# A change to a kernel

A Trainium2 kernel in raw Bass. Each change is traced through the code before it is run; then its result is given, and at the end why.

## The inputs

From the reference program:

~~~python
D_MODEL = 1024
BATCH = 1
SEQ = 2048
DEPTH = 1
D_MIX = D_MODEL
D_MLSTM = D_MIX // 2
N_MLSTM_HEADS = 4
MLSTM_HEAD_DIM = D_MLSTM // N_MLSTM_HEADS
D_CONV = D_MIX - D_MLSTM
CONV_WIDTH = 3
CHUNK = 64
FORGET_BIAS_LO = 3.0
FORGET_BIAS_HI = 6.0
N_GROUPS = 4
EXPERTS_PER_GROUP = 8
N_EXPERTS = N_GROUPS * EXPERTS_PER_GROUP
TOP_K = 2
D_FF_EXPERT = D_MODEL // 2
MOE_BLOCK = 128
RMS_EPS = 1e-6
F_OFF = 4 * D_MLSTM + N_MLSTM_HEADS
D_PROJ = 4 * D_MLSTM + 2 * N_MLSTM_HEADS + 3 * D_CONV
SPLIT_POINTS = (
    D_MLSTM,
    2 * D_MLSTM,
    3 * D_MLSTM,
    4 * D_MLSTM,
    4 * D_MLSTM + N_MLSTM_HEADS,
    4 * D_MLSTM + 2 * N_MLSTM_HEADS,
    4 * D_MLSTM + 2 * N_MLSTM_HEADS + D_CONV,
    4 * D_MLSTM + 2 * N_MLSTM_HEADS + 2 * D_CONV,
)
kernel_name = "hymba_mlstm_shortconv_hmoe_block"
_drawn_inputs = setup_inputs
def setup_inputs(seed: int = 0) -> dict:
    key = jax.random.key(seed)
    ks = jax.random.split(key, 16)
    nrm = jax.random.normal
    x = nrm(ks[0], (BATCH, SEQ, D_MODEL), jnp.float32)
    norm_mix = 1.0 + 0.02 * nrm(ks[1], (DEPTH, D_MODEL), jnp.float32)
    w_in = nrm(ks[2], (DEPTH, D_MODEL, D_PROJ), jnp.float32) * (D_MODEL ** -0.5)
    b_in = 0.01 * nrm(ks[3], (DEPTH, D_PROJ), jnp.float32)
    b_in = b_in.at[:, F_OFF:F_OFF + N_MLSTM_HEADS].add(
        jnp.linspace(FORGET_BIAS_LO, FORGET_BIAS_HI, N_MLSTM_HEADS, dtype=jnp.float32))
    conv_w = nrm(ks[4], (DEPTH, CONV_WIDTH, D_CONV), jnp.float32) * (CONV_WIDTH ** -0.5)
    w_out = nrm(ks[5], (DEPTH, D_MIX, D_MODEL), jnp.float32) * (D_MIX ** -0.5)
    norm_ffn = 1.0 + 0.02 * nrm(ks[6], (DEPTH, D_MODEL), jnp.float32)
    w_group = nrm(ks[7], (DEPTH, D_MODEL, N_GROUPS), jnp.float32) * (D_MODEL ** -0.5)
    b_group = 0.01 * nrm(ks[8], (DEPTH, N_GROUPS), jnp.float32)
    w_expert = nrm(ks[9], (DEPTH, D_MODEL, N_EXPERTS), jnp.float32) * (D_MODEL ** -0.5)
    b_expert = 0.01 * nrm(ks[10], (DEPTH, N_EXPERTS), jnp.float32)
    w_gate = nrm(ks[11], (DEPTH, N_EXPERTS, D_MODEL, D_FF_EXPERT), jnp.float32) * (D_MODEL ** -0.5)
    w_up = nrm(ks[12], (DEPTH, N_EXPERTS, D_MODEL, D_FF_EXPERT), jnp.float32) * (D_MODEL ** -0.5)
    w_down = nrm(ks[13], (DEPTH, N_EXPERTS, D_FF_EXPERT, D_MODEL), jnp.float32) * (D_FF_EXPERT ** -0.5)
    norm_final = 1.0 + 0.02 * nrm(ks[14], (D_MODEL,), jnp.float32)
    return {
        'x': x, 'norm_mix': norm_mix, 'w_in': w_in, 'b_in': b_in, 'conv_w': conv_w,
        'w_out': w_out, 'norm_ffn': norm_ffn, 'w_group': w_group, 'b_group': b_group,
        'w_expert': w_expert, 'b_expert': b_expert, 'w_gate': w_gate, 'w_up': w_up,
        'w_down': w_down, 'norm_final': norm_final,
    }
def setup_inputs(seed=0):
    import zlib
    import numpy as np
    out = dict(_drawn_inputs(seed))
    spreads = {}
    factors = {'b_group': 6.146, 'b_expert': 4.629, 'norm_final': 8.26, 'norm_ffn': 2.729}
    for name, (base, spread) in spreads.items():
        noise = np.random.default_rng([zlib.crc32(name.encode()), seed]).standard_normal(out[name].shape)
        drawn = base * np.exp(spread * noise) if base else spread * noise
        out[name] = jnp.asarray(drawn.astype(out[name].dtype))
    for name, factor in factors.items():
        out[name] = (out[name] * factor).astype(out[name].dtype)
    return out
~~~

## The kernel

This version passes the check below. Parts that the changes do not touch are left out, as marked.

~~~python
import math
from contextlib import ExitStack
import concourse.bass as bass
from concourse import mybir
P = 128
F32 = mybir.dt.float32
I32 = mybir.dt.int32
ALU = mybir.AluOpType
ACT = mybir.ActivationFunctionType
AX = mybir.AxisListType
H = 4
CW = 3
NG, EG = 4, 8
CAP = 160
EPS = 1e-6
NEG = -1e30
def build(nc, x, xT_d, w_slots, channel_d, bias_d, w_out, w_router, late_d, gfin_d, w_gu, w_dn, out):
    _, S, D = x.shape
    NE, FF = w_gu.shape[0], w_dn.shape[1] * 256
    DM = D // 2
    DH = DM // H
    KT = D // P
    NTILE = S // P
    CT = 4
    TB = CT * P
    NB = S // TB
# ... lines 27 to 30 left out
    WC = 256
    WG = WC + 2 * H
# ... lines 33 to 39 left out
    R1 = CAP - P
    TQ = P // R1
    TC = D // TQ
    NR = NG + NE
# ... lines 44 to 47 left out
    hn2_d = nc.dram_tensor("hn2_rows", (S, D), F32, kind="Internal").ap()
# ... lines 49 to 53 left out
    with ExitStack() as ctx:
        sems = {}
        def S_(name):
            if name not in sems:
                sems[name] = ctx.enter_context(nc.semaphore(name))
            return sems[name]
        def sb(name, shape, dt=F32):
            return ctx.enter_context(nc.sbuf_tensor(name, shape, dt))
        PROJ = ctx.enter_context(nc.psum_tensor("ps_proj", [P, 2, 512], F32))
        SC = ctx.enter_context(nc.psum_tensor("ps_scores", [P, 512], F32))
        RB = ctx.enter_context(nc.psum_tensor("ps_rows", [P, 512], F32))
        NUM = ctx.enter_context(nc.psum_tensor("ps_num", [P, 2, 512], F32))
        STA = ctx.enter_context(nc.psum_tensor("ps_state", [P, 2, 512], F32))
# ... lines 67 to 78 left out
        gffn, brt = late[:, 0:D], late[:, D:D + NR]
        wrt = sb("wrt", [P, KT, NR])
# ... lines 81 to 84 left out
        ones = sb("ones", [P, P])
        cmask = sb("cmask", [H, TB])
        ww = [sb(f"ww{i}", [P, KT * WG]) for i in range(2)]
# ... lines 88 to 91 left out
        st2 = sb("st2", [P, 2, 2])
        hnT = sb("hnT", [P, KT, TB])
# ... lines 94 to 100 left out
        uu = sb("uu", [P, MT, TB + 2])
        zz = sb("zz", [P, TB])
        rdiag = zz[:].rearrange("p (t c) -> p t c", c=P)
        yT = sb("yT", [P, KT, TB])
# ... lines 105 to 115 left out
        xres = [sb(f"xres{i}", [P, D]) for i in range(2)]
        x2_pair = sb("x2", [P, 2, D])
        x2 = [x2_pair[:, i, :] for i in range(2)]
        hn2 = [sb(f"hn2_{i}", [P, D]) for i in range(2)]
        rows = [buf[0:H, j * TB:(j + 1) * TB] for buf in (*x2, *hn2) for j in range(2)]
# ... lines 121 to 126 stand in the diff
        wdh = [og[:].rearrange("p t c -> p (t c)"), vx[:].rearrange("p t h e -> p (t h e)")[:, 0:2 * D]]
        wd = [wdh[f // 2][:, (f % 2) * D:(f % 2 + 1) * D] for f in range(FT)]
        assert D == 2 * FF and FT == 4
# ... lines 130 to 135 left out
        idx_x2, idx_out = [sb(f"idx_{i}", [P, NE], I32) for i in ("x2", "out")]
        idx4_x2, idx4_out = [sb(f"idx4_{i}", [P, NE], I32) for i in ("x2", "out")]
# ... lines 138 to 141 left out
        SLOTS = P + TQ * R1
# ... lines 143 to 148 left out
        before = sb("before", [P, CT + 1, NE])
        tab = sb("tab", [2 * NE, CAP])
        tab4 = sb("tab4", [2 * NE, P])
# ... lines 152 to 211 left out
        KH, TH = KT // 2, TB // 2
        SPLIT = ["q", "q", "k", "k", "cc", "cx", "cb", "cc", "cx", "cb"]
        NS, RUN = len(SPLIT), 4
# ... lines 215 to 230 left out
        RQ = len(rounds)
# ... lines 232 to 263 left out
        xraw = wo[:].rearrange("p k n -> p (k n)")[:, 0:KT * TB].rearrange("p (k t) -> p k t", t=TB)
        FIRST_BANK = [PROJ[:, 0, :], PROJ[:, 1, :], NUM[:, 0, :], NUM[:, 1, :],
                      STA[:, 0, :], STA[:, 1, :], PROJ[:, 0, :], PROJ[:, 1, :]]
        XRAW_LOADED = ["xraw_loaded0", "xT_loaded0", "xraw_loaded1", "xT_loaded1"]
# ... lines 268 to 272 left out
        def wsum(s, i, first=False):
            at = 4 if s == 0 and not first else s % 2 if s < RUN else 2 + s % 2
# ... lines 275 to 285 left out
        def out_read(b, p, name):
            return b * NOR + p * len(OUT_READS) + out_read_no[name]
# ... lines 288 to 335 left out
        def own_instruction(eng):
            eng.sem_inc(S_("waits_done"), 1)
        block = ctx.enter_context(nc.Block())
        @block.sync
        def _(sp):
            def load_x(b, t):
                row = (b * CT + t) * P
                if not isinstance(b, int):
                    row = nc.s_assert_within(row, TB, S - P)
                sp.dma_start(xin[t][:], xd[bass.ds(row, P)]).then_inc(S_(f"x_loaded{t}"), 16)
            def load_xT(b, half):
                col = b * TB
                if not isinstance(b, int):
                    col = nc.s_assert_within(col, TB, S - TB)
                src = xT_d[4 * half * P:4 * (half + 1) * P, bass.ds(col, TB)]
                sp.dma_start(hnT[:, 4 * half:4 * half + 4, :], src.rearrange("(k p) t -> p k t", p=P)
                             ).then_inc(S_(f"xT_loaded{half}"), 16)
            def load_xres(b, t):
                sp.dma_start(xres[t % 2][:], xd[bass.ds((b * CT + t) * P, P)]).then_inc(
                    S_(f"xres_loaded{t % 2}"), 16)
            def load_w(n):
                w = KT * (WG if n == OG else WC)
                sp.dma_start(ww[n % 2][:, 0:w], w_slots[n, :, 0:w]).then_inc(S_(f"w_loaded{n % 2}"), 16)
            def load_xraw(j):
# ... lines 360 to 382 stand in the diff
            load_x(0, 2)
            load_x(0, 3)
            load_w(5)
            sp.dma_start(bias[:], bias_d.partition_broadcast(P)).then_inc(S_("biases_loaded"), 16)
            with sp.Fori(0, NB) as b:
                with sp.If(b < 1):
                    for n in range(4):
# ... lines 390 to 394 left out
                        if n == 1:
# ... lines 396 to 400 left out
                            sp.dma_start(wrt[:], w_router.rearrange("p (k n) -> p k n", k=KT)
# ... lines 402 to 442 left out
                sp.dma_start(vflat[:, 0:KH * 512], wt_d[2]).then_inc(S_("w_out_sum_loaded4"), 16)
# ... lines 444 to 456 left out
                for t in range(2, CT):
                    sp.wait_ge(S_("out_read"), out_read(b, 0, "c11"))
                    own_instruction(sp)
                    sp.wait_ge(S_("residual_added"), b * 6 + (1 if t == 2 else 3))
# ... lines 461 to 481 left out
            sp.wait_ge(S_("logits_emptied"), NTILE)
# ... lines 483 to 499 left out
        def _(pe):
# ... lines 501 to 508 left out
            def round_(b, r):
                bank, parts, _ = rounds[r]
                if r < 2:
                    if b > 0:
                        pe.wait_ge(S_("out_read"), out_read(b - 1, 1, ("c11", "c12")[r]))
                    else:
                        pe.wait_ge(S_("bank_emptied"), 3 + r)
                elif RQ <= r < RQ + 2:
                    pe.wait_ge(S_("v_read"), v_read(b, ("c11", "c12")[r - RQ]))
# ... lines 518 to 521 left out
            def part(b, s, i, place, new):
# ... lines 523 to 535 left out
                for k in range(KH):
                    if s == 0 and i in (1, 2):
                        pe.wait_ge(S_("hnT_ready"), b * KT + KH * (i - 1) + k + 1)
# ... lines 539 to 541 left out
            def out_part(b, p, i, place, new):
# ... lines 543 to 547 left out
                if p == 1 and i in (1, 7, 6, 5):
                    pe.wait_ge(S_("out_read"), out_read(b, 0, {1: "c11", 7: "u3", 6: "c12", 5: "c21"}[i]))
                if i in (2, 3, 4):
                    pe.wait_ge(S_("out_read"), out_read(b, p, {2: "p1", 3: "u2", 4: "u4"}[i]))
# ... lines 552 to 576 left out
            def v_part(b, i):
# ... lines 578 to 585 left out
                if i in (2, 3, 4):
                    pe.wait_ge(S_("v_read"), v_read(b, {2: "p1", 3: "u2", 4: "c22"}[i]))
                x_ = {1: hnT[:, 0:KH, 0:TH], 2: hnT[:, KH:KT, 0:TH], 3: hnT[:, KH:KT, TH:TB],
                      4: xsum[3], 5: xsum[0], 6: xsum[1], 7: xsum[2]}[i]
                w_ = v_place(i).rearrange("p (k c) -> p k c", c=WC)
                for m in range(2):
                    for k in range(KH):
                        mm = pe.matmul(V_BANK[i][:, m * WC:(m + 1) * WC], x_[:, k, m * P:(m + 1) * P], w_[:, k, :],
                                       start=(i not in (2, 4) and m == 0 and k == 0), stop=(k == KH - 1),
                                       skip_group_check=True)
                mm.then_inc(S_("v_part_done"), 1)
            def norm_rows(b):
                pe.wait_ge(S_("rdiag_ready"), b + 1)
                pe.matmul(RB[:], ones[:], zz[:], start=True, stop=True
                          ).then_inc(S_("norm_rows_done"), 1)
            pe.sem_inc(S_("hn2T_done"), 2)
            pe.sem_inc(S_("logits_done"), 1)
            def first_gates():
                for k in range(KT):
# ... lines 605 to 612 stand in the diff
                        mm = pe.matmul(FIRST_BANK[t][:, 0:WC], xraw[:, k, t * P:(t + 1) * P], slot_weights(4, k, 0, WC),
                                       start=(k == 0), stop=(k == KT - 1))
                        if k == KT - 1:
                            mm.then_inc(S_("proj_done"), 1)
                w_here(0, 5)
                for t in range(CT):
                    if t >= 2:
                        pe.wait_ge(S_("bank_emptied"), t - 1)
                    for k in range(KT):
                        mm = pe.matmul(FIRST_BANK[CT + t][:, 0:WG], xraw[:, k, t * P:(t + 1) * P],
                                       slot_weights(5, k, 0, WG), start=(k == 0), stop=(k == KT - 1))
                    mm.then_inc(S_("proj_done"), 1)
# ... lines 625 to 635 stand in the diff
                for half in range(2):
                    for i in range(4):
# ... lines 638 to 649 stand in the diff
                pe.wait_ge(S_("mask_ready"), r)
                pe.matmul(SC[:, 0:CT * NE], upper[:], picks[:, 384:384 + CT * NE], start=True, stop=False)
                pe.matmul(SC[:, 0:CT * NE], ones[:], before[:, 0:CT].rearrange("p t e -> p (t e)"), start=False,
                          stop=True).then_inc(S_("ranks_done"), 1)
            def route_table(r):
                pe.wait_ge(S_("hot_ready"), r)
                for i in range(JT):
                    mm = pe.matmul(RB[0:2 * NE, 0:CAP], tok_w[:, i * 2 * NE:(i + 1) * 2 * NE],
                                   hot[i // CT][:, i % CT, :], start=(i == 0), stop=(i == JT - 1))
                mm.then_inc(S_("table_done"), 1)
            def half_ranks(i):
                pe.wait_ge(S_("mask_ready"), NB + i)
                pe.matmul(RB[:, 0:TL * NE], upper[:], picks[:, 384:384 + TL * NE], start=True, stop=False)
                pe.matmul(RB[:, 0:TL * NE], ones[:], before[:, i * TL:(i + 1) * TL].rearrange("p t e -> p (t e)"),
# ... lines 664 to 675 left out
            for b in range(NB):
# ... lines 677 to 695 left out
                pe.wait_ge(S_("table_added"), b)
# ... lines 697 to 719 left out
                for c in range(CT):
# ... lines 721 to 742 left out
                    if c == 0:
                        pe.wait_ge(S_("hn2T_ready"), b * 2 * CT)
# ... lines 745 to 769 left out
                for p in range(2):
                    if p == 1 and b < NB - 1:
                        norm_rows(b + 1)
                    for i, bank, new in OUT_PARTS:
                        out_part(b, p, i, OUT_BANK[bank], new)
                        if p == 1 and i == 1:
                            router_turn(b, 0)
                        if p == 1 and i == 7:
                            router_logits(b * CT, 0)
                        if p == 1 and i == 6:
                            router_turn(b, 1)
                        if p == 1 and i == 2:
# ... lines 782 to 790 stand in the diff
            pe.matmul(SC[:, 2 * NE:4 * NE], tab4[:], ident[0:2 * NE, 0:2 * NE], start=False, stop=False,
                      skip_group_check=True)
            half_table(0)
            half_ranks(1)
            pe.wait_ge(S_("logits_emptied"), NTILE)
            pe.matmul(STA[:, 0, 0:NE], ones[:], before[:, CT, :], start=True, stop=True)
            half_table(1).then_inc(S_("table_turned"), 1)
            GU = [PROJ[:, 0, :], PROJ[:, 1, :], SC[:], RB[:]]
            YM = [STA[:, 1, :], NUM[:, 0, :]]
            YT = NUM[:, 1, 0:TC]
            def x_transposes(k, emptied_items):
# ... lines 802 to 808 left out
                if kind(k) == "S":
# ... lines 810 to 832 left out
            def down(k, turned):
                small = kind(k) == "S"
                for half in range(2):
                    if half == 1:
                        pe.wait_ge(S_("xT_ready"), parts_before(turned))
# ... lines 838 to 862 left out
            with pe.Fori(0, OVG) as g:
                with pe.If(g * OVS < n):
# ... lines 865 to 870 left out
        def _(act):
# ... lines 872 to 874 left out
                    act.activation(xin[t][:], xin[t][:], ACT.Square, accum_out=ssx[:, 0, t:t + 1]
                                   ).then_inc(S_("ss_ready"), 1)
# ... lines 877 to 886 stand in the diff
                ex = picks[:, 0:(NG + 1) * tiles]
                act.wait_ge(S_("route_exp_in"), r)
                act.activation(ex, ex, ACT.Exp).then_inc(S_("route_exp"), 1)
            with act.Fori(0, NB) as b:
                with act.If(b > 0):
                    router_act(b * CT - 1)
                    route_exp(b, CT)
                def exp_o(s):
                    for t in range(CT):
                        sm, k_, per = emptied(number[("o", (s, t))])
                        act.wait_ge(sm, b * per + k_)
                        half = og[:, t, s * WC:(s + 1) * WC]
# ... lines 899 to 902 left out
                with act.If(b < 1):
# ... lines 904 to 912 left out
                act.activation(rows[4][:, :], RB[0:H, :], ACT.Abs).then_inc(S_("soft_step"), 1)
# ... lines 914 to 953 left out
                def squares_of(t):
                    g = b * CT + t
                    act.wait_ge(S_("out_read"), x2_whole(b, t))
                    own_instruction(act)
                    act.dma_start(x2_d[bass.ds(g * P, P)], x2[t % 2][:]).then_inc(S_(f"x2_stored{t % 2}"), 16)
# ... lines 959 to 965 left out
                def store_rows(t):
                    g = b * CT + t
                    act.wait_ge(S_("hn2_ready"), g + 1)
                    act.dma_start(hn2_d[bass.ds(g * P, P)], hn2[t % 2][:]).then_inc(S_(f"hn2_stored{t % 2}"), 16)
                squares_of(0)
                squares_of(1)
                store_rows(0)
                router_act(b * CT)
                store_rows(1)
                router_act(b * CT + 1)
                squares_of(2)
                with act.If(b > NB - 2):
                    route_exp(NB, TL)
                    router_act(NTILE - 2)
                    own_instruction(act)
                squares_of(3)
                store_rows(2)
                with act.If(b < NB - 1):
# ... lines 984 to 990 stand in the diff
            def x_turned(k):
                for half in range(2):
                    act.wait_ge(S_("xT_done"), parts_before(k) + half + 1)
                    act.activation(xT[:, 4 * half:4 * half + 4, 0:P], NUM[:, half, :].rearrange("p (k t) -> p k t", k=4),
                                   ACT.Copy).then_inc(S_("xT_ready"), 1)
                if kind(k) == "S":
                    return
                act.wait_ge(S_("xT_done"), parts_before(k) + 3)
                act.activation(xT[:, :, P:CAP].rearrange("p (j c) i -> p j c i", j=TQ),
                               STA[:, 0, 0:TC].rearrange("p (c j i) -> p j c i", j=TQ, i=R1),
                               ACT.Copy).then_inc(S_("xT_ready"), 1)
            def silu(k):
                n_ = columns[kind(k)]
                for half in range(2):
# ... lines 1005 to 1008 left out
                    for m in (2 * half, 2 * half + 1):
                        src = [PROJ[:, 0, :], PROJ[:, 1, :], SC[:], RB[:]][m]
# ... lines 1011 to 1030 left out
            with act.Fori(0, OVG) as g:
                with act.If(g * OVS < n):
# ... lines 1033 to 1035 left out
                        silu(i)
                        row_squares(i)
        @block.gpsimd
# ... lines 1039 to 1048 stand in the diff
            pool.memset(vx[:, :, :, DH:E1], 1.0).then_inc(m, 1)
            pool.memset(mp[:], 0.0).then_inc(m, 1)
            pool.memset(mhalf[:], -0.5).then_inc(m, 1)
# ... lines 1052 to 1063 left out
            for tile, step, base in ((order, -1, EG), (eidx, 1, 0), (ksteps, CAP, 0), (item_n, 1, 0), (slot_no[:, 0:CAP], 1, 0)):
                pool.iota(tile[:, :], pattern=[[step, tile.shape[1]]], base=base, channel_multiplier=0,
                          allow_small_or_imprecise_dtypes=True).then_inc(rc, 1)
            for j in range(1, TQ):
# ... lines 1068 to 1081 left out
            pool.memset(tab[:], 0.0).then_inc(rc, 1)
            pool.memset(before[:], 0.0).then_inc(rc, 1)
            pool.memset(over_pad, 0.0).then_inc(rc, 1)
            pool.wait_ge(rc, 13 + TQ)
            pool.iota(over_pad[:, :, 0:1], pattern=[[1, CAP], [0, 1]], base=S, channel_multiplier=0,
                      allow_small_or_imprecise_dtypes=True).then_inc(rc, 1)
            for j in range(TQ):
                pool.wait_ge(rc, 14 + TQ + j)
                pool.memset(jcol[j * R1:(j + 1) * R1], j).then_inc(rc, 1)
            pool.wait_ge(rc, NRC - 1)
            pool.memset(kept_first[:, 0:1], -64.0 * 2 * S).then_inc(rc, 1)
# ... lines 1093 to 1102 left out
            def weight_sums(b, s):
# ... lines 1104 to 1115 left out
                elif s == RUN:
                    pool.wait_ge(S_("out_read"), b * NOR)
# ... lines 1118 to 1125 left out
                at = (b * NS + s) * 4
                pool.tensor_tensor(wsum(s, 1, first), a21, a22, ALU.add).then_inc(ready, 1)
                pool.wait_ge(ready, at + 1)
# ... lines 1129 to 1131 left out
                pool.wait_ge(ready, at + 2)
                own_instruction(pool)
                pool.tensor_tensor(wsum(s, 4, first), a12, wsum(s, 2, first), ALU.subtract).then_inc(ready, 1)
            def w_out_sums(step):
# ... lines 1136 to 1165 left out
                for j in range(2):
                    store(2, j, xres[j][:])
            def load_w_v():
                for t_, n, kh in ((hn2[0], 7, 0), (hn2[1], 7, 1), (xres[0], 6, 0), (xres[1], 6, 1)):
                    pool.dma_start(t_[:], w_slots[n, :, kh * VQ:(kh + 1) * VQ]).then_inc(S_("w_v_loaded"), 16)
            def w_v_sums():
                a11, a12, a21, a22 = [t_[:] for t_ in (xres[0], xres[1], hn2[0], hn2[1])]
# ... lines 1173 to 1180 left out
                pool.tensor_tensor(a11, a22, a11, ALU.subtract).then_inc(made, 1)
                pool.wait_ge(made, 3)
                pool.dma_start(wv_d[1], a11).then_inc(kept, 16)
# ... lines 1184 to 1189 stand in the diff
            load_w_v()
            weight_sums(0, 0)
            with pool.Fori(0, NB) as b:
                for s in range(1, RUN):
                    weight_sums(b, s)
                    if s == 1:
                        with pool.If(b < 1):
                            w_v_sums()
                            own_instruction(pool)
                    if s == 2:
                        with pool.If(b < 1):
                            w_out_sums(0)
                            own_instruction(pool)
                    if s == 3:
                        with pool.If(b < 1):
# ... lines 1205 to 1209 left out
                with pool.If(b < 1):
# ... lines 1211 to 1213 left out
                    weight_sums(b, s)
                with pool.If(b < NB - 1):
                    weight_sums(b + 1, 0)
# ... lines 1217 to 1222 stand in the diff
                                       ALU.add).then_inc(S_("ms2_ready"), 1)
                    pool.wait_ge(S_("ms2_ready"), g + 1)
                    if t >= 2:
                        pool.wait_ge(S_("hn2_ready"), g - 1)
                    else:
                        pool.wait_ge(S_("hn2_ready"), b * CT)
                    pool.tensor_tensor(st2[:, t % 2, 1:2], st2[:, t % 2, 0:1], mhalf[:], ALU.pow
                                       ).then_inc(S_("rs2_ready"), 1)
            pool.wait_ge(S_("over_cleared"), 16)
            for i in range(2):
                pool.wait_ge(S_(f"hn2_stored{i}"), 16 * NTILE // 2)
                pool.wait_ge(S_(f"x2_stored{i}"), 16 * NTILE // 2)
            def gather(k, col, turned, tail_after=None):
                pool.wait_ge(S_("xT_done"), parts_before(turned))
                own_instruction(pool)
                pool.indirect_dma_start(xg[:], None, hn2_d, bass.IndirectOffsetOnAxis(ap=idx[:, col:col + 1], axis=0),
                                        bounds_check=S - 1, oob_is_err=False
                                        ).then_inc(S_("x_gathered"), 16)
                if kind(k) == "S":
# ... lines 1242 to 1331 left out
            with pool.Fori(0, OVG) as g:
                with pool.If(g * OVS < n):
                    with pool.Fori(0, OVS) as j:
# ... lines 1335 to 1341 left out
                        pool.dma_start(over_l[:, 0, :], over_d[bass.ds(o * CAP, P)]).then_inc(S_("over_loaded"), 16)
# ... lines 1343 to 1345 left out
                        pool.wait_ge(S_("over_loaded"), 16 * (TQ + 1) * (o + 1))
# ... lines 1347 to 1357 left out
                        pool.tensor_scalar(over_l[:, 1, 0:1], over_l[:, 1, 0:1], float(TQ), None, ALU.mult).then_inc(st, 1)
# ... lines 1359 to 1378 left out
        def _(dve):
# ... lines 1380 to 1384 left out
            def norm_scaled(b, half):
                dve.wait_ge(S_("norm_rows_done"), b + 1)
                dve.wait_ge(S_(f"xT_loaded{half}"), 16 * (b + 1))
                for k in range(4 * half, 4 * half + 4):
                    dve.scalar_tensor_tensor(out=hnT[:, k, :], in0=hnT[:, k, :], scalar=gmix[:, k:k + 1], in1=RB[:],
                                             op0=ALU.mult, op1=ALU.mult).then_inc(S_("hnT_ready"), 1)
            def gate_first(n):
# ... lines 1392 to 1394 left out
                if s == 1:
                    dve.scalar_tensor_tensor(out=gt[:, t, :], in0=ps[:, WC:WG], scalar=r_, in1=bgt, op0=ALU.mult,
                                             op1=ALU.add).then_inc(S_("gates_ready"), 1)
                dve.scalar_tensor_tensor(out=og[:, t, s * WC:(s + 1) * WC], in0=ps[:, 0:WC], scalar=r_,
                                         in1=bvo[:, 1, s * WC:(s + 1) * WC], op0=ALU.mult, op1=ALU.add
# ... lines 1400 to 1410 stand in the diff
            norm_diagonals(0)
            dve.wait_ge(S_("biases_loaded"), 16)
# ... lines 1413 to 1416 left out
            for k in range(KT):
                dve.tensor_tensor(hnT[:, k, :], xraw[:, k, :], RB[:], ALU.mult).then_inc(S_("hnT_ready"), 1)
            def x_sums(b, which):
                b11, b12 = hnT[:, 0:KH, 0:TH], hnT[:, 0:KH, TH:TB]
                b21, b22 = hnT[:, KH:KT, 0:TH], hnT[:, KH:KT, TH:TB]
# ... lines 1422 to 1439 left out
            def logits(g, t):
                dve.wait_ge(S_("logits_done"), g + 2)
                dve.wait_ge(S_("rs2_ready"), g + 2)
# ... lines 1443 to 1456 left out
            class Route:
# ... lines 1458 to 1518 left out
                def counts(self):
                    if self.t0 == 0:
                        self.then(dve.tensor_copy(before[:, 0], before[:, CT]))
                    for t in range(self.T):
                        at = self.t0 + t
# ... lines 1524 to 1564 left out
            def route_added(r):
                dve.wait_ge(S_("table_done"), r)
                dve.tensor_tensor(tab[:], tab[:], RB[0:2 * NE, 0:CAP], ALU.add).then_inc(S_("table_added"), 1)
# ... lines 1568 to 1583 left out
            with dve.Fori(0, NB) as b:
# ... lines 1585 to 1588 left out
                def sums(r):
# ... lines 1590 to 1593 left out
                    for s, name, h in reads:
                        ps = PROJ[:, bank, h * TH:(h + 1) * TH]
                        b0, b1 = part_bias(s, 0), part_bias(s, 1)
                        c11, c12, c21, c22 = [target(s, m, t) for m in range(2) for t in range(2)]
# ... lines 1598 to 1606 left out
                        if name == "u4":
                            dve.wait_ge(Q, summed(b, s, "u2"))
                            dve.tensor_tensor(c12, ps, c21, ALU.add).then_inc(Q, 1)
                        if name == "c11":
                            dve.tensor_scalar(c11, ps, b0, None, ALU.add).then_inc(Q, 1)
                        if name == "c22":
                            dve.wait_ge(Q, summed(b, s, "u4"))
# ... lines 1614 to 1620 left out
                        if name == "c21":
                            if (s, "u3") in sum_no:
                                dve.wait_ge(Q, summed(b, s, "u3"))
# ... lines 1624 to 1675 left out
                def v_reads(names):
                    c11, c12, c21, c22 = [vx[:, 2 * t:2 * t + 2, 2 * ch:2 * ch + 2, 0:DH] for ch in range(2)
# ... lines 1678 to 1683 left out
                    for name in names:
# ... lines 1685 to 1696 left out
                        if name == "u4":
                            dve.tensor_tensor(c12, ps, c21, ALU.add).then_inc(R, 1)
                        if name == "c22":
                            dve.tensor_tensor(c22, ps, c12, ALU.add).then_inc(R, 1)
                        if name == "c12":
                            dve.tensor_tensor(c12, ps, c12, ALU.add).then_inc(R, 1)
                        if name == "c21":
                            dve.tensor_tensor(c21, ps, c21, ALU.add).then_inc(R, 1)
                        if name == "d22":
                            dve.tensor_tensor(c22, c22, rise, ALU.add).then_inc(R, 1)
# ... lines 1707 to 1755 left out
                dve.tensor_tensor(rows[4][:, :].rearrange("h (c t) -> h c t", c=CT),
                                  rows[2][:, :].rearrange("h (c t) -> h c t", c=CT),
                                  r_end.broadcast_to([H, CT, P]), ALU.add).then_inc(S_("rows_w_ready"), 1)
# ... lines 1759 to 1770 left out
                dve.tensor_copy(cols[:], STA[:, 0, 0:5 * CT * H]).then_inc(S_("cols_ready"), 1)
                dve.wait_ge(S_("cols_ready"), b + 1)
                dve.tensor_copy(uu[:, :, 0:2], uu[:, :, TB:TB + 2]).then_inc(S_("halo_ready"), 1)
                dve.wait_ge(S_("halo_ready"), b + 1)
                EM, DC = 2 * CT * H, 3 * CT * H
                def gate_u(m):
                    s = RUN + 1 + 3 * (m // 2)
                    dve.wait_ge(S_("sums_out"), summed(b, s, "c21" if m % 2 else "c12"))
                    dve.tensor_tensor(uu[:, m, 2:TB + 2], uu[:, m, 2:TB + 2], cc[:, m % 2, :], ALU.mult
                                      ).then_inc(S_("u_ready"), 1)
                def taps(m):
# ... lines 1782 to 1785 left out
                    dve.tensor_scalar(y, uu[:, m, 0:TB], cwc[:, 0, m:m + 1], None, ALU.mult).then_inc(z, 1)
# ... lines 1787 to 1790 left out
                def gated(m):
# ... lines 1792 to 1794 left out
                    dve.wait_ge(S_("sums_out"), summed(b, s, "c21" if m % 2 else "c12"))
                    dve.tensor_tensor(y, y, cc[:, m % 2, :], ALU.mult).then_inc(S_("conv_ready"), 1)
                def ysums(p, which):
                    tA, tB = slice(2 * p * P, (2 * p + 1) * P), slice((2 * p + 1) * P, (2 * p + 2) * P)
                    a11, a12, a21, a22 = yT[:, 0:KH, tA], yT[:, KH:KT, tA], yT[:, 0:KH, tB], yT[:, KH:KT, tB]
                    ready, at = S_("ysum_ready"), b * 8 + p * 4
                    for i in which:
# ... lines 1802 to 1805 left out
                        if i == 2:
                            dve.wait_ge(ready, at + 2)
                            dve.tensor_tensor(ysum(p, 2), ysum(p, 1), a11, ALU.subtract).then_inc(ready, 1)
                        if i == 4:
                            dve.wait_ge(ready, at + 3)
                            dve.tensor_tensor(ysum(p, 4), a12, ysum(p, 2), ALU.subtract).then_inc(ready, 1)
                sums(RQ)
                for c in range(CT):
# ... lines 1814 to 1826 left out
                    at = RQ + 1 + 5 * c
# ... lines 1828 to 1893 left out
                def out_reads(p, names):
                    c11, c12, c21, c22 = [x2[m][:, h * 512:(h + 1) * 512] for m in range(2) for h in range(2)]
                    r11, r12, r21, r22 = [xres[m][:, h * 512:(h + 1) * 512] for m in range(2) for h in range(2)]
# ... lines 1897 to 1899 left out
                    for name in names:
                        if name in ("p1", "u2"):
                            m = 0 if name == "p1" else 1
                            g = b * CT + 2 * p + m
                            if p == 1:
# ... lines 1905 to 1908 left out
                                dve.wait_ge(S_("hn2_ready"), b * CT + m + 1)
                            else:
# ... lines 1911 to 1914 left out
                                dve.wait_ge(S_("hn2_ready"), b * CT)
                            own_instruction(dve)
                        if name in ("c11", "r12", "r21"):
                            m = 1 if name == "r21" else 0
                            dve.wait_ge(S_(f"xres_loaded{m}"), 16 * (2 * b + p + 1))
# ... lines 1920 to 1925 left out
                        if name in reads:
                            dve.wait_ge(Q, out_read(b, p, reads[name]))
                        if name in ("r12", "r21", "r22"):
                            dve.wait_ge(Q, out_read(b, p, "u3"))
                        if name in ("c12", "c21"):
                            dve.wait_ge(A, b * 6 + p * 3 + (1 if name == "c12" else 3))
# ... lines 1932 to 1937 left out
                        if name == "u4":
                            dve.tensor_tensor(c12, ps, c21, ALU.add).then_inc(Q, 1)
                        if name == "c22":
                            dve.tensor_tensor(c22, ps, c12, ALU.add).then_inc(Q, 1)
                        if name == "u3":
                            dve.tensor_tensor(c21, ps, c21, ALU.add).then_inc(Q, 1)
                        if name == "r12":
                            dve.tensor_tensor(c12, c12, r12, ALU.add).then_inc(A, 1)
                        if name == "r21":
                            dve.tensor_tensor(c21, c21, r21, ALU.add).then_inc(A, 1)
                        if name == "r22":
                            dve.tensor_tensor(c22, c22, r22, ALU.add).then_inc(A, 1)
                        if name == "c12":
                            dve.tensor_tensor(c12, ps, c12, ALU.add).then_inc(Q, 1)
                        if name == "c21":
                            dve.tensor_tensor(c21, ps, c21, ALU.add).then_inc(Q, 1)
                def normed_rows(t):
                    g = b * CT + t
                    if t >= 2:
                        dve.wait_ge(S_(f"hn2_stored{t % 2}"), 16 * (2 * b + 1))
                        own_instruction(dve)
                    dve.wait_ge(S_("rs2_ready"), g + 2)
                    own_instruction(dve)
                    dve.scalar_tensor_tensor(out=hn2[t % 2][:], in0=x2[t % 2][:], scalar=st2[:, t % 2, 1:2],
                                             in1=gffn, op0=ALU.mult, op1=ALU.mult).then_inc(S_("hn2_ready"), 1)
                early = Route(NB, 0, TL, 0, [hot_half[0][:, j] for j in range(2)], RB)
# ... lines 1964 to 1968 left out
                out_reads(0, ("p1",))
# ... lines 1970 to 1973 left out
                out_reads(0, ("u2", "c11", "u4", "c22", "u3", "r12", "r21", "r22"))
                with dve.If(b < NB - 1):
                    norm_diagonals(b + 1)
                    own_instruction(dve)
# ... lines 1978 to 1983 stand in the diff
                    own_instruction(dve)
                logits(b * CT, 0)
                with dve.If(b < NB - 1):
                    norm_scaled(b + 1, 1)
                    own_instruction(dve)
                out_reads(1, ("u2",))
                with dve.If(b < NB - 1):
                    x_sums(b + 1, (1,))
                    own_instruction(dve)
                out_reads(1, ("c11",))
                logits(b * CT + 1, 1)
                with dve.If(b < NB - 1):
                    x_sums(b + 1, (3,))
                    own_instruction(dve)
                with dve.If(b > NB - 2):
# ... lines 1999 to 2005 stand in the diff
                    early.counts()
                    own_instruction(dve)
                out_reads(1, ("c21",))
                normed_rows(2)
                with dve.If(b > NB - 2):
                    early.weights()
                    early.rows_token()
                    early.rows_weight()
# ... lines 2014 to 2025 stand in the diff
            last.groups(NTILE)
            last.first()
# ... lines 2028 to 2030 left out
            last.rows_token()
            last.weights()
# ... lines 2033 to 2038 stand in the diff
                at[0] += 1
                ins.then_inc(it, 1)
                dve.wait_ge(it, at[0])
# ... lines 2042 to 2050 left out
            def decoded(rows_, code, n_, pad_, after):
                above = prod3.rearrange("p r e -> p (r e)")[:, 0:n_ * EG].rearrange("p (r g) -> p r g", g=EG)
                then(dve.tensor_tensor(above, code.unsqueeze(2).broadcast_to([P, n_, EG]),
                                       code8[:].unsqueeze(1).broadcast_to([P, n_, EG]), ALU.is_gt))
# ... lines 2055 to 2193 left out
            def rows_finished(k, col):
# ... lines 2195 to 2226 left out
                dve.tensor_reduce(parts[:, TQ:TQ + 1], parts[:, 0:TQ], AX.X, ALU.add).then_inc(ts, 1)
# ... lines 2228 to 2237 left out
            dve.wait_ge(S_("gfin_loaded"), 16 * (1 + TQ))
# ... lines 2239 to 2254 left out
def _packed(i):
    import numpy as np
    P = 128
# ... lines 2258 to 2270 left out
    w_slots = np.zeros((len(cols), P, d // P * (wc + h2)), np.float32)
# ... lines 2272 to 2302 left out
~~~

## The check

Each version is built for the chip and then run in the instruction-level simulator with its race detector on. The run must end, and the outputs must be finite and agree with the reference within bounds. A version can fail by a data race, a semaphore race, a deadlock, NaN or inf, wrong values, a read of memory that it has not written, or a refusal by the build. The simulator fills memory that was never written with NaN and refuses most reads of bytes that still belong to an earlier tile. The race detector takes semaphore waits and drains, with what follows from them, as order. Queue order serves between TensorE's matmuls and transposes, except in the row-tile case below; on another engine it does not order a compute instruction's write after an earlier compute instruction's read, whatever the distance. It also counts as data races, when nothing orders them, two engines on one PSUM bank and 32-partition quadrant, reads included; two matmuls from different row tiles of one tiling mode into one bank and quadrant; and two Pool instructions in which different Q7 cores both read or both write the same 16 partitions, the cores being counted from each operand's start partition. A wait on an engine's compute instruction covers its earlier compute instructions. Most reads of SBUF or PSUM bytes last written under another tensor's name are refused, padding included.

## Change 1, to the kernel above

~~~diff
--- before.py
+++ after.py
@@ -121,6 +121,7 @@
         rows[2] = rows[7]
         row3 = x2_pair[:].rearrange("p i (h t) -> p (i h) t", t=TB)
         hn2T = sb("hn2T", [P, KT, P])
+        hn2T_last = hnT[:].rearrange("p k t -> p (k t)")[:, 0:KT * P].rearrange("p (k t) -> p k t", t=P)
         lg = sb("lg", [P, CT, NR])
         NWS = KT // 2
         wgu = [wo[:, 2 * j:2 * j + 2, :].rearrange("p a n -> p (a n)") for j in range(NWS)]
@@ -360,23 +361,18 @@
                 src = xT_d[2 * j * P:2 * (j + 1) * P, 0:TB]
                 sp.dma_start(xraw[:, 2 * j:2 * j + 2, :], src.rearrange("(k p) t -> p k t", p=P)
                              ).then_inc(S_(XRAW_LOADED[j]), 16)
-            def load_first_x(k):
-                sp.dma_start(xraw[:, k, :], xT_d[k * P:(k + 1) * P, 0:TB]
-                             ).then_inc(S_(XRAW_LOADED[0] if k else "x_first_loaded"), 16)
-            def load_first_w(k0, k1, name):
-                at = slice(k0 * WC, k1 * WC)
-                sp.dma_start(ww[0][:, at], w_slots[4, :, at]).then_inc(S_(name), 16)
+            def load_first_w(half):
+                at = slice(half * KH * WC, (half + 1) * KH * WC)
+                sp.dma_start(ww[0][:, at], w_slots[4, :, at]).then_inc(S_("w_loaded0" if half else "w_first_loaded"), 16)
             def load_v(b, i):
                 src = {1: w_slots[6, :, 0:VQ], 2: w_slots[6, :, VQ:2 * VQ], 4: w_slots[7, :, VQ:2 * VQ],
                        5: wv_d[0], 6: wv_d[1], 7: wv_d[2], 3: wv_d[3]}[i]
                 sp.dma_start(v_place(i), src).then_inc(v_loaded(0, i)[0], 16)
-            load_first_x(0)
-            load_first_w(0, 1, "w_first_loaded")
-            load_first_x(1)
-            load_first_w(1, KH, "w_second_loaded")
+            load_xraw(0)
+            load_first_w(0)
             load_xraw(1)
-            load_first_w(KH, KT, "w_loaded0")
             load_x(0, 0)
+            load_first_w(1)
             load_xraw(2)
             load_x(0, 1)
             load_xraw(3)
@@ -605,8 +601,6 @@
                     pe.wait_ge(S_("xg_ready"), k + 1)
                     if k == 0:
                         pe.wait_ge(S_("w_first_loaded"), 16)
-                    if k == 1:
-                        pe.wait_ge(S_("w_second_loaded"), 16)
                     if k == KH:
                         w_here(0, 4)
                     for t in range(CT):
@@ -625,11 +619,6 @@
                     if t == 0:
                         pe.wait_ge(S_("masks_ready"), 1)
                         norm_rows(0)
-            def warm_up(n):
-                pe.wait_ge(S_("mask_step"), 1)
-                for i in range(n):
-                    pe.matmul(RB[:, 0:P], ones[:], ones[:], start=True, stop=True)
-            warm_up(7)
             first_gates()
             def router_turn(b, t):
                 pe.wait_ge(S_("out_read"), x2_whole(b, t))
@@ -638,12 +627,12 @@
                         k = 4 * half + i
                         mm = pe.transpose(NUM[:, half, i * P:(i + 1) * P], x2[t % 2][:, k * P:(k + 1) * P], ident[:])
                     mm.then_inc(S_("hn2T_done"), 1)
-            def router_logits(g, t):
+            def router_logits(g, t, turned=hn2T):
                 pe.wait_ge(S_("wrt_ready"), 1)
                 pe.wait_ge(S_("hn2T_ready"), 2 * g + 2)
                 pe.wait_ge(S_("logits_emptied"), g)
                 for k in range(KT):
-                    mm = pe.matmul(STA[:, 0, 0:NR], hn2T[:, k, :], wrt[:, k, :], start=(k == 0),
+                    mm = pe.matmul(STA[:, 0, 0:NR], turned[:, k, :], wrt[:, k, :], start=(k == 0),
                                    stop=(k == KT - 1))
                 mm.then_inc(S_("logits_done"), 1)
             def route_ranks(r):
@@ -782,9 +771,10 @@
                             router_logits(b * CT + 1, 1)
             router_turn(NB - 1, CT - 2)
             half_ranks(0)
+            pe.wait_ge(S_("hn2T_ready"), 2 * (NTILE - 2) + 2)
+            router_turn(NB - 1, CT - 1)
             router_logits(NTILE - 2, CT - 2)
-            router_turn(NB - 1, CT - 1)
-            router_logits(NTILE - 1, CT - 1)
+            router_logits(NTILE - 1, CT - 1, hn2T_last)
             pe.wait_ge(S_("table_added"), NB)
             pe.matmul(SC[:, 0:2 * NE], tab[:, 0:P], ident[0:2 * NE, 0:2 * NE], start=True, stop=False,
                       skip_group_check=True)
@@ -877,10 +867,10 @@
             act.dma_start(by_channel[:], channel_d).then_inc(S_("by_channel_loaded"), 16)
             norm_squares(0)
             act.wait_ge(S_("by_channel_loaded"), 16)
-            def router_act(g):
+            def router_act(g, to=hn2T):
                 act.wait_ge(S_("hn2T_done"), 2 * g + 4)
                 for half in range(2):
-                    act.activation(hn2T[:, 4 * half:4 * half + 4, :],
+                    act.activation(to[:, 4 * half:4 * half + 4, :],
                                    NUM[:, half, :].rearrange("p (k t) -> p k t", k=4),
                                    ACT.Copy).then_inc(S_("hn2T_ready"), 1)
             def route_exp(r, tiles):
@@ -984,7 +974,7 @@
                     router_act(b * CT + 2)
                     own_instruction(act)
                 with act.If(b > NB - 2):
-                    router_act(NTILE - 1)
+                    router_act(NTILE - 1, hn2T_last)
                     own_instruction(act)
                 store_rows(3)
             route_exp(NB + 1, TL)
@@ -1039,10 +1029,10 @@
         def _(pool):
             pool.sem_inc(S_("rs2_ready"), 1)
             m = S_("mask_step")
-            pool.memset(ones[:], 1.0).then_inc(m, 1)
             pool.memset(ident[:], 0.0).then_inc(m, 1)
             pool.memset(cneg[:], 0.0).then_inc(m, 1)
             pool.memset(upper[:], 1.0).then_inc(m, 1)
+            pool.memset(ones[:], 1.0).then_inc(m, 1)
             pool.memset(cmask[:], 1.0).then_inc(m, 1)
             pool.memset(uu[:], 0.0).then_inc(m, 1)
             pool.memset(cst[:], 0.0).then_inc(m, 1)
@@ -1184,6 +1174,15 @@
                 pool.tensor_tensor(a12, a12, a11, ALU.subtract).then_inc(made, 1)
                 pool.wait_ge(made, 4)
                 pool.dma_start(wv_d[3], a12).then_inc(kept, 16)
+            def last_residuals():
+                b = NB - 1
+                for m, n, read in ((0, 1, "c22"), (1, 0, "u3"), (1, 1, "u3")):
+                    pool.wait_ge(S_(f"xres_loaded{m}"), 16 * 2 * (b + 1))
+                    pool.wait_ge(S_("out_read"), out_read(b, 1, "u3"))
+                    own_instruction(pool)
+                    half = slice(n * 512, (n + 1) * 512)
+                    pool.tensor_tensor(x2[m][:, half], x2[m][:, half], xres[m][:, half], ALU.add
+                                       ).then_inc(S_("residual_added"), 1)
             def clear_over_slots():
                 pool.dma_start(over_d[0:OVMAX * CAP].rearrange("(k s) o -> k (s o)", k=OVMAX),
                                over_pad.rearrange("k s o -> k (s o)")).then_inc(S_("over_cleared"), 16)
@@ -1217,6 +1216,9 @@
                     norm_scales(b + 1)
                 for t in range(CT):
                     g = b * CT + t
+                    if t == 2:
+                        with pool.If(b > NB - 2):
+                            last_residuals()
                     pool.wait_ge(S_("ss2_ready"), g + 1)
                     own_instruction(pool)
                     pool.tensor_scalar(st2[:, t % 2, 0:1], st1[:, t % 2, 3:4], 1.0 / D, EPS, ALU.mult,
@@ -1400,11 +1402,8 @@
                                          ).then_inc(S_("bank_emptied"), 1)
             dve.wait_ge(S_("by_channel_loaded"), 16)
             for j in range(4):
+                dve.wait_ge(S_(XRAW_LOADED[j]), 16)
                 for k in (2 * j, 2 * j + 1):
-                    if k == 0:
-                        dve.wait_ge(S_("x_first_loaded"), 16)
-                    else:
-                        dve.wait_ge(S_(XRAW_LOADED[j]), 16)
                     dve.tensor_scalar(xraw[:, k, :], xraw[:, k, :], gmix[:, k:k + 1], None, ALU.mult
                                       ).then_inc(S_("xg_ready"), 1)
             dve.wait_ge(S_("masks_ready"), 1)
@@ -1978,6 +1977,12 @@
                 out_reads(0, ("c12", "c21"))
                 normed_rows(0)
                 normed_rows(1)
+                with dve.If(b > NB - 2):
+                    dve.wait_ge(S_("table_added"), NB - 1)
+                    dve.tensor_copy(tab4[:].rearrange("n (j i) -> n j i", j=TQ),
+                                    tab[:, P:CAP].unsqueeze(1).broadcast_to([2 * NE, TQ, R1])
+                                    ).then_inc(S_("table_added"), 1)
+                    own_instruction(dve)
                 out_reads(1, ("p1",))
                 with dve.If(b < NB - 1):
                     norm_scaled(b + 1, 0)
@@ -1999,7 +2004,11 @@
                     early.groups(NTILE - TL)
                     early.first()
                     own_instruction(dve)
-                out_reads(1, ("u4", "c22", "u3", "r12", "r21", "r22", "c12"))
+                out_reads(1, ("u4", "c22", "u3"))
+                with dve.If(b < NB - 1):
+                    out_reads(1, ("r12", "r21", "r22"))
+                    own_instruction(dve)
+                out_reads(1, ("c12",))
                 with dve.If(b > NB - 2):
                     early.second()
                     early.masks()
@@ -2014,12 +2023,10 @@
                     logits(NTILE - 2, CT - 2)
                     early.place()
                     early.one_hot()
-                    dve.wait_ge(S_("table_added"), NB - 1)
-                    dve.tensor_copy(tab4[:].rearrange("n (j i) -> n j i", j=TQ),
-                                    tab[:, P:CAP].unsqueeze(1).broadcast_to([2 * NE, TQ, R1])
-                                    ).then_inc(S_("table_added"), 1)
                     own_instruction(dve)
-                normed_rows(3)
+                with dve.If(b < NB - 1):
+                    normed_rows(3)
+                    own_instruction(dve)
             logits(NTILE - 1, CT - 1)
             dve.sem_inc(rt, NSTEP - early.n)
             last = Route(NB, TL, TL, 2 * TL, [hot_half[1][:, j] for j in range(2)], RB)
@@ -2033,6 +2040,10 @@
             last.rows_weight()
             last.place()
             last.one_hot()
+            dve.wait_ge(S_("hn2_stored1"), 16 * (2 * (NB - 1) + 1))
+            dve.wait_ge(S_("rs2_ready"), NTILE + 1)
+            dve.scalar_tensor_tensor(out=hn2[1][:], in0=x2[1], scalar=st2[:, 1, 1:2], in1=gffn, op0=ALU.mult,
+                                     op1=ALU.mult).then_inc(S_("hn2_ready"), 1)
             it = S_("item_step")
             at = [0]
             def then(ins):
~~~

### Trace

1. The hunks in order.
- `hn2T_last` is added, a view of the first `KT*P` = 1024 columns of `hnT`.
- SP: the first x and w loads become whole `load_xraw(0)` and two half loads of `ww[0]`. `x_first_loaded` and `w_second_loaded` disappear.
- PE: the `w_second_loaded` wait and `warm_up(7)` go.
- PE: `router_logits` takes `turned`. In the tail, the last `router_turn` (bank NUM) moves ahead of `router_logits(NTILE - 2, ...)`, behind a `hn2T_ready` wait.
- ACT: `router_act` takes `to`, and tile NTILE-1 goes to `hn2T_last`.
- Pool: the `ones` memset moves to fourth place. `last_residuals` is new and adds `xres` into `x2` for the last block's p=1, incrementing `residual_added`.
- DVE: the xraw waits are one per pair. The `tab4` copy moves earlier. r12/r21/r22 of p=1 and `normed_rows(3)` are guarded by `b < NB - 1`. The last tile's `hn2` write moves after `last.one_hot()`.

Sizes: S=2048, D=1024, NTILE=16, TB=512, NB=4, CT=4.

2. Start loads. `load_xraw(0)` adds 16 to `XRAW_LOADED[0]`, and DVE waits 16 on `XRAW_LOADED[j]` before both k of the pair. `load_first_w(0)` covers k 0..3 and signals `w_first_loaded`, which PE waits at k == 0. Half 1 signals `w_loaded0`, and `w_here(0, 4)` at k == KH presumably waits on that; its body is left out. Each removed semaphore loses its wait as well as its increment. This closes.

3. `ones` moves. `warm_up` waited `mask_step` 1 for it and is gone. The first printed matmul that needs it, `norm_rows(0)`, stands behind `pe.wait_ge(S_("masks_ready"), 1)`. The Pool waits on `m` in lines 1052 to 1063 are left out. The other tiles named in the moved group, `ident`, `cneg` and `upper`, now complete at lower counts than before, so counts sized for the old order are still sufficient for them.

4. `last_residuals`: could Pool and DVE meet on `x2`? With b=3, Pool waits `out_read(3, 1, "u3")`. That DVE instruction follows u4 and c22, so the reads of c12 and c21 and the write of c22 are covered. Pool then adds r12, r21, r22. DVE's c12 waits `A` at b*6+3+1 = 22, and c21 waits 24. Before Pool, DVE supplied 18 for blocks 0..2 and 3 for p=0, so 21; Pool makes 22, 23, 24. The numbers match, and in the right order (c12 first).

5. Is `residual_added` a semaphore race with two engines incrementing? Pool's first increment follows u3 of p=1, issued after c21 of p=0, which itself waited for 21. SP's waits for p=0 at 19 and 21 are met by DVE's increments alone. `xres_loaded` 16*2*4 = 128 is the value that 16*(2b+p+1) gives. Operands are SBUF on Pool, all from partition 0. No cycle forms: Pool has already produced tiles 12 and 13 of `rs2_ready` when it reaches t == 2, and DVE's path to u3 needs no later one. Closed.

6. PE tail. `half_ranks(0)`, then `hn2T_ready` at 2*14+2 = 30, meaning that ACT has copied tile 14 out of NUM. Only then does `router_turn(3, 3)` overwrite NUM. `router_act(14)` stands before `squares_of(3)` on ACT, so nothing circular there. The turn's `x2_whole` wait needs c21, issued on DVE before `logits(14, 2)`. Consistent.

7. `hn2T_last`: ACT writes `hnT` columns after `hn2T_done` 2*15+4 = 34, a PE increment after all PE matmuls on `hnT` of block 3. The norm_scaled and x_sums calls printed for the following block are guarded off at b=3. The tile is under the same tensor name. `router_logits(15, ..., hn2T_last)` waits `hn2T_ready` 32. No fault seen.

8. `tab4`: the copy waits `table_added` 3 and makes 4. PE's tail waits `table_added` NB = 4. Where `route_added(3)` sits in block 3 is in left-out lines, so its order relative to the new place is not printed. No finding rests on it.

9. The moved row normalisation: who waits for its increment? DVE's `hn2_ready` increments come from `normed_rows`, four per block. With the guard, block 3 supplies only t=0, 1, 2, so the count at the end of DVE's loop is 12 + 3 = 15. The sixteenth comes from the new `scalar_tensor_tensor` after `last.one_hot()`.

ACT in block 3 still ends with `store_rows(3)`, a context line outside any If:
`act.wait_ge(S_("hn2_ready"), g + 1)` with g = 3*4+3 = 15, so it waits for 16. Only after the loop does ACT reach `route_exp(NB + 1, TL)`.

10. Can DVE get to the sixteenth increment without that exponential? Its order is `logits(15, 3)`, `last.groups(NTILE)`, `last.first()`, left-out lines, `last.rows_token()`, `last.weights()`, `last.rows_weight()`, `last.place()`, `last.one_hot()`, then the `hn2[1]` write. `route_exp` transforms `picks` in place on ACT, on a handshake: ACT waits `route_exp_in` and increments `route_exp`. The early half has the matching pattern: `early.groups`, `early.first`, `early.second`, ACT's `route_exp(NB, TL)`, then `early.weights`.

The exact `route_exp` wait inside `Route` is in left-out lines 1524 to 1564. Yet the expert weights that `weights` and `rows_weight` put into the table come from that `Exp`, and both stand before the moved write. A wait for round NB+1 therefore has to stand among those calls, or the exponential would be read without order.

11. The cycle: ACT stands at `hn2_ready` >= 16 ahead of `route_exp(NB + 1, TL)`. DVE stands inside the `last` steps for `route_exp` of round NB+1, ahead of the sixteenth increment. No other printed line increments `hn2_ready`, and ACT takes its stream in order, ScalarE being strict FIFO by the Trainium skill's TensorE page. Before the change, `normed_rows(3)` ran inside the loop, ahead of `last`, so the count reached 16 with ACT still free.

Could something release ACT earlier? Pool's waits on `hn2_ready` only read it: for t=3 it waits g-1 = 14, met at 15. Pool then makes `rs2_ready` 17 and later stops at `hn2_stored1`, which needs `store_rows(3)`. PE waits for the second half's masks. Nobody breaks the ring.

12. Weighing. The residual move, the aliased `hn2T_last` and the start loads hold on the printed lines. The delayed `hn2` write strands ACT at `store_rows(3)` on every schedule, while DVE needs the exponential behind it. The only reservation is that DVE's `route_exp` wait is unprinted. Were it absent, the unordered read of `picks` would be the failure instead. The forecast is a deadlock in the last block's tail.

Verdict before the run: it deadlocks (chance of passing: 4 in 100).

### Result

The version deadlocked.

~~~text
DeadlockException: Deadlock detected!
simulate(): machine quiescent with 43 timeline(s) still parked — deadlock:
  core 0 I-10466: parked on SemWait { wait: SyncWait { sync_type: semaphore, id: 203, ant_name: Some("hn2_stored1"), wait_mode: sem_ge_imm, wait_value: Some(128), wait_reg: None }, receive_overhead_ns: 8 }
  core 0 I-13896: parked on SemWait { wait: SyncWait { sync_type: semaphore, id: 198, ant_name: Some("route_exp"), wait_mode: sem_ge_imm, wait_value: Some(5), wait_reg: None }, receive_overhead_ns: 7 }
  core 0 I-352: parked on SemWait { wait: SyncWait { sync_type: semaphore, id: 141, ant_name: Some("x_gathered"), wait_mode: sem_ge_imm, wait_value: Some(16), wait_reg: None }, receive_overhead_ns: 0 }
  core 0 I-5501: parked on SemWait { wait: SyncWait { sync_type: semaphore, id: 187, ant_name: Some("first_hot_ready"), wait_mode: sem_ge_imm, wait_value: Some(2), wait_reg: None }, receive_overhead_ns: 29 }
[cut]
~~~

## Trying a fix

Steps 9 to 11 found it: `route_exp` 5 is round NB+1, likely DVE's wait in `last`; `hn2_stored1` 128 is Pool's `16 * NTILE // 2`. ACT's own wait is cut. The repair moves only the last `store_rows(3)` behind that exponential, keeping the late row write.

~~~diff
--- before.py
+++ after.py
@@ -977,6 +977,10 @@
                     router_act(NTILE - 1, hn2T_last)
                     own_instruction(act)
-                store_rows(3)
+                with act.If(b < NB - 1):
+                    store_rows(3)
+                    own_instruction(act)
             route_exp(NB + 1, TL)
+            act.wait_ge(S_("hn2_ready"), NTILE)
+            act.dma_start(hn2_d[(NTILE - 1) * P:NTILE * P], hn2[1][:]).then_inc(S_("hn2_stored1"), 16)
             def x_turned(k):
                 for half in range(2):
~~~

ACT now reaches round NB+1 without the sixteenth `hn2_ready`, so DVE can finish `last`, write `hn2[1]` and release the store. The count of `hn2_stored1` stays 8 stores, 128, and DVE's wait for 112 is met by seven. The main risk is hidden: `logits_emptied` 16 now precedes the final read of `x2[1]` and `gffn`, and left-out loads on SP may reuse those bytes. That keeps the odds moderate. Chance of passing: 62 in 100.

The patched version passed the check.

The run confirms that with the last store behind `route_exp(NB + 1, TL)` the program ends and its values agree; the patched version was not run on a chip. The patch cures the fault and keeps the late `hn2[1]` write. It gives up only the in-loop place of that store. The other place to mend is VectorE's moved write, put back ahead of `last`. The added `own_instruction(act)` was not tested alone.

## Why change 1 failed

The rule that decides the case is that ScalarE's stream waits in order, from the code and the strict FIFO cited in step 11: a wait that cannot yet be met also holds back everything queued behind it. In the passing kernel `normed_rows(3)` ran inside the loop, before `last`, which protected these lines.

A chip would hang too (not run): the Trainium skill's page on debugging hangs lists unsatisfiable semaphore waits as a cause.

The trace in hindsight. The forecast was right, and by the right cause. Steps 9 to 11 decided it, and their ring between ScalarE and VectorE holds.

Recounted: `residual_added` 18 + 3 = 21, then 22 to 24; `hn2T_done` 2 + 32 = 34; `rs2_ready` 1 + 16 = 17.

Step 10 inferred the `route_exp` wait in left-out lines; the message shows such a wait, at 5. Step 11's remark that Pool stops at `hn2_stored1` agrees with the message. Its remark that PE waits for the second half's masks is not confirmed: the message shows a wait parked at `first_hot_ready` 2. If that wait is PE's in `half_table(1)`, whose body is left out, PE had already passed the masks. Either way PE could not release ScalarE, so the ring is unchanged. Steps 2, 3 and 8 rested partly on left-out lines. The patched version keeps what those steps examined and passed, so the check found no fault there.

To carry over. When a producer's increment is moved behind a cross-engine handshake, find every wait on that semaphore and check what the waiting engine has queued behind it. A consumer left in place ahead of the other half of the handshake closes a cycle.
